# A change to a kernel

A Trainium2 kernel in Tile. Each change is traced through the code before it is run; then its result is given, and at the end why.

## The inputs

From the reference program:

~~~python
D_MODEL = 1024
BATCH = 1
SEQ = 512
DEPTH = 2
MIX_A = D_MODEL // 2
RET_HEADS = 4
RET_HEAD_DIM = (D_MODEL - MIX_A) // RET_HEADS
RET_WIDTH = RET_HEADS * RET_HEAD_DIM
IN_COLS = 2 * MIX_A + 4 * RET_WIDTH
CONV_WIDTH = 31
RET_CHUNK = 128
ROPE_BASE = 10000.0
S5_GROUP = 16
S5_GROUPS = D_MODEL // S5_GROUP
S5_STATE = 64
D_FF = 4 * D_MODEL
N_EVEN = (DEPTH + 1) // 2
N_ODD = DEPTH // 2
EPS = 1e-6
kernel_name = "hybrid_conv_retention_s5_adaln_encoder"
_drawn_inputs = setup_inputs
def setup_inputs(seed: int = 0) -> dict:
    key = jax.random.key(seed)
    ks = jax.random.split(key, 32)
    f32 = jnp.float32
    def nrm(k, shape, scale):
        return jax.random.normal(k, shape, f32) * scale
    P, G, Cg = S5_STATE, S5_GROUPS, S5_GROUP
    return {
        "x": nrm(ks[0], (BATCH, SEQ, D_MODEL), 1.0),
        "c": nrm(ks[1], (BATCH, D_MODEL), 1.0),
        "norm_g": 1.0 + nrm(ks[2], (DEPTH, 2, D_MODEL), 0.05),
        "ada_w": nrm(ks[3], (DEPTH, D_MODEL, 6 * D_MODEL), 0.5 * D_MODEL ** -0.5),
        "ada_b": nrm(ks[4], (DEPTH, 6 * D_MODEL), 0.02),
        "w_in": nrm(ks[5], (N_EVEN, D_MODEL, IN_COLS), D_MODEL ** -0.5),
        "conv_w": nrm(ks[6], (N_EVEN, CONV_WIDTH, MIX_A), CONV_WIDTH ** -0.5),
        "conv_b": nrm(ks[7], (N_EVEN, MIX_A), 0.02),
        "cln_g": 1.0 + nrm(ks[8], (N_EVEN, MIX_A), 0.05),
        "cln_b": nrm(ks[9], (N_EVEN, MIX_A), 0.02),
        "w_out": nrm(ks[10], (N_EVEN, MIX_A + RET_WIDTH, D_MODEL), (MIX_A + RET_WIDTH) ** -0.5),
        "s5_lam_re": -0.5 + nrm(ks[11], (N_ODD, 2, G, P), 0.01),
        "s5_lam_im": math.pi * jnp.arange(P, dtype=f32) + nrm(ks[12], (N_ODD, 2, G, P), 0.01),
        "s5_log_step": jax.random.uniform(ks[13], (N_ODD, 2, G), f32,
                                          math.log(1e-3), math.log(1e-1)),
        "s5_b_re": nrm(ks[14], (N_ODD, 2, G, P, Cg), (2 * Cg) ** -0.5),
        "s5_b_im": nrm(ks[15], (N_ODD, 2, G, P, Cg), (2 * Cg) ** -0.5),
        "s5_c_re": nrm(ks[16], (N_ODD, 2, G, Cg, P), 0.5),
        "s5_c_im": nrm(ks[17], (N_ODD, 2, G, Cg, P), 0.5),
        "s5_d": nrm(ks[18], (N_ODD, D_MODEL), 1.0),
        "w_glu_a": nrm(ks[19], (N_ODD, D_MODEL, D_MODEL), D_MODEL ** -0.5),
        "w_glu_b": nrm(ks[20], (N_ODD, D_MODEL, D_MODEL), D_MODEL ** -0.5),
        "w_fc1": nrm(ks[21], (DEPTH, D_MODEL, D_FF), D_MODEL ** -0.5),
        "w_fc2": nrm(ks[22], (DEPTH, D_FF, D_MODEL), D_FF ** -0.5),
        "norm_f": 1.0 + nrm(ks[23], (D_MODEL,), 0.05),
    }
def setup_inputs(seed=0):
    import zlib
    import numpy as np
    out = dict(_drawn_inputs(seed))
    spreads = {}
    factors = {'conv_b': 8.0,
     'cln_g': 7.474,
     'cln_b': 27.933,
     's5_lam_re': 200.0,
     's5_lam_im': 27.128,
     's5_log_step': 37.392,
     's5_b_re': 37.008,
     's5_b_im': 36.624,
     's5_c_re': 35.352,
     's5_c_im': 36.2}
    for name, (base, spread) in spreads.items():
        noise = np.random.default_rng([zlib.crc32(name.encode()), seed]).standard_normal(out[name].shape)
        drawn = base * np.exp(spread * noise) if base else spread * noise
        out[name] = jnp.asarray(drawn.astype(out[name].dtype))
    for name, factor in factors.items():
        out[name] = (out[name] * factor).astype(out[name].dtype)
    return out
~~~

## The kernel

This version passes the check below. Parts that the changes do not touch are left out, as marked.

~~~python
import math
import numpy as np
import concourse.bacc as bacc
import concourse.bass as bass
import concourse.tile as tile
from concourse import mybir
from contextlib import ExitStack
from concourse.bass_utils import run_bass_kernel_spmd as _run
F32 = mybir.dt.float32
F32R = mybir.dt.float32r
I32 = mybir.dt.int32
AF = mybir.ActivationFunctionType
ALU = mybir.AluOpType
MUL, ADD, SUB = ALU.mult, ALU.add, ALU.subtract
P = 128
S = 512
D = 1024
NT = D // P
FF = 4096
HEADS = 4
TAPS = 31
G = 64
L = 8
NK = S // L
EPS = 1e-6
def _units(w):
    k, m = w.shape
    v = w.reshape(k // 1024, 8, P, m // P, P)
    return np.ascontiguousarray(v.transpose(3, 0, 2, 1, 4)).reshape(m // P, k // 1024, P, 1024)
def _consts():
    half = 64
    inv = 10000.0 ** (-np.arange(0, P, 2, dtype=np.float64) / P)
    ang = np.arange(S, dtype=np.float64)[None, :] * inv[:, None]
    rope = np.empty((P, 2, S), np.float32)
    rope[:half, 0] = rope[half:, 0] = np.cos(ang)
    rope[:half, 1] = -np.sin(ang)
    rope[half:, 1] = np.sin(ang)
    gam = 1.0 - 2.0 ** (-5.0 - np.arange(HEADS, dtype=np.float64))
    dist = np.abs(np.arange(896)[None, :] - 384 - np.arange(P)[:, None]).astype(np.float64)
    dec = gam[None, :, None] ** dist[:, None, :] * P ** -0.5
    diag = np.zeros((16, G, 16), np.float32)
    diag[np.arange(16), :, np.arange(16)] = 1.0
# ... lines 43 to 51 left out
def _layout(i):
# ... lines 53 to 66 left out
    o["cvw"] = cw.reshape(P, 4 * TAPS)
    o["cvp"] = np.concatenate([f[n][0].reshape(4, P).T for n in ("conv_b", "cln_g", "cln_b")], axis=1)
    o["w_out"] = _units(f["w_out"][0])
    o["w_ga"] = _units(f["w_glu_a"][0])
    o["w_gb"] = _units(f["w_glu_b"][0])
# ... lines 72 to 74 left out
    for n in ("lam_re", "lam_im"):
        o[n] = f["s5_" + n][0].transpose(0, 2, 1).reshape(P, G)
    o["lstep"] = np.repeat(f["s5_log_step"][0][:, None, :], 64, axis=1).reshape(P, G)
    bc = [f["s5_" + n][0].transpose(0, 3, 1, 2) for n in ("c_re", "c_im")]
    bc += [f["s5_" + n][0].transpose(0, 2, 1, 3) for n in ("b_re", "b_im")]
    o["bc"] = np.stack(bc, axis=2).reshape(P, 4, 8, 128).transpose(2, 0, 1, 3)
    bt = np.stack([f["s5_" + n][0].transpose(3, 1, 0, 2).reshape(16, 16, 512) for n in ("b_re", "b_im")], axis=2)
    o["bt"] = np.repeat(bt.transpose(1, 0, 2, 3), 8, axis=1)
    o["dsk"] = np.broadcast_to(f["s5_d"][0].reshape(1, D), (16, D))
    o.update(_consts())
    return {k: np.ascontiguousarray(v) for k, v in o.items()}
def _fit(fn, lo, hi, deg):
    x = np.cos(np.pi * (np.arange(400) + 0.5) / 400) * (hi - lo) / 2 + (hi + lo) / 2
    return np.polynomial.Chebyshev.fit(x, fn(x), deg, domain=[lo, hi]).convert(
        kind=np.polynomial.Polynomial).coef
class Kern:
    def __init__(self, tc, a):
        self.tc, self.nc, self.a = tc, tc.nc, a
        self.bg = []
        self.debt = 0.0
        self.pin = False
        self.stack = ExitStack()
    def step(self, us):
        self.debt += us
        while self.debt > 0 and self.bg:
            try:
                c = next(self.bg[0])
                self.debt -= c
                self.spent = getattr(self, 'spent', 0) + c
            except StopIteration:
                self.bg.pop(0)
        if not self.bg:
            self.debt = 0.0
    def drain(self, until=None):
        while self.bg and (until is None or until in self.bg):
            self.step(1.0)
    def psum(self):
        return self.pp.tile([P, 512], F32, name="ps", tag="ps")
    def work(self, shape=(P, 512), dt=F32):
        return self.wk.tile(list(shape), dt, name="wk", tag="wk")
    def mm(self, out, lhsT, rhs, start=True, stop=True, **kw):
        i = self.nc.tensor.matmul(out, lhsT=lhsT, rhs=rhs, start=start, stop=stop, **kw)
        if self.pin:
            self.tc.keep_in_program_order(i)
        return i
    def load(self, out, src):
        self.tc.keep_in_program_order(self.nc.sync.dma_start(out, src))
    def load_unit(self, src):
        raw = self.raw.tile([P, 1024], F32, name="raw", tag="raw")
        self.load(raw, src)
        return raw
    def split_unit(self, raw):
        nc = self.nc
        hi = self.wh.tile([P, 1024], F32R, name="wh", tag="wh")
        lo = self.wl.tile([P, 1024], F32R, name="wl", tag="wl")
        nc.scalar.copy(hi, raw)
        nc.vector.tensor_tensor(lo, raw, hi.bitcast(F32), SUB)
        return hi, lo
    def unit(self, src):
        return self.split_unit(self.load_unit(src))
    def mm3(self, ps, w, k, x, first, last):
        hi, lo = w[0][:, k * P:(k + 1) * P], w[1][:, k * P:(k + 1) * P]
        self.mm(ps, hi, x[0], first, False)
        self.mm(ps, hi, x[1], False, False)
        self.mm(ps, lo, x[0], False, last)
    def gemm(self, srcs, xs, done, group=1, korder=range(8), pace=0.0):
        srcs = list(srcs)
        gs = group if isinstance(group, (list, tuple)) else [group]
        m = gi = 0
        while m < len(srcs):
            g = gs[min(gi, len(gs) - 1)]
            gi += 1
            part = srcs[m:m + g]
            ws = [self.unit(s) for s in part]
            pss = [self.psum() for _ in part]
            ks = list(korder)
            for n, k in enumerate(ks):
                for w, ps in zip(ws, pss):
                    self.mm3(ps, w, k, xs[k], n == 0, n == len(ks) - 1)
            for j, ps in enumerate(pss):
                done(m + j, ps)
                self.step(pace)
            m += len(part)
    def split(self, src, dst=None, tag=("hh", "hl")):
        nc = self.nc
        hi = self.hp.tile([P, 512], F32R, name=tag[0], tag=tag[0])
        lo = self.hp.tile([P, 512], F32R, name=tag[1], tag=tag[1])
        nc.scalar.copy(hi, src)
        nc.vector.tensor_tensor(lo, src, hi.bitcast(F32), SUB)
        return hi, lo
    def col_sums(self, ps, col, tiles):
        for b in range(4):
            for n, t in enumerate(tiles):
                self.mm(ps[:, col + b:col + b + 1], t[:, b * P:(b + 1) * P], self.one,
                        n == 0, n == len(tiles) - 1)
    def rsqrt(self, ps, n, scale):
        nc = self.nc
        v = self.sm.tile([P, 16], F32, name="rv", tag="rv")[:, :n]
        r = self.sm.tile([P, 16], F32, name="rr", tag="rr")[:, :n]
        t = self.sm.tile([P, 16], F32, name="rt", tag="rt")[:, :n]
        nc.vector.tensor_scalar(v, ps[:, :n], scale, EPS, MUL, ADD)
        nc.scalar.activation(t, v, AF.Sqrt)
        nc.vector.reciprocal(r, t)
        nc.vector.tensor_tensor(t, r, r, MUL)
        nc.vector.tensor_tensor(t, t, v, MUL)
        nc.vector.tensor_scalar(t, t, -0.5, 1.5, MUL, ADD)
        nc.vector.tensor_tensor(r, r, t, MUL)
        return r
    def bcast(self, ps, v):
        for b in range(4):
            self.mm(ps[:, b * P:(b + 1) * P], v[:, b:b + 1].broadcast_to([P, P]), self.ident)
    def add_sq(self, i, t):
        nc = self.nc
        if i == 0:
            self.ssq = self.acc.tile([P, 512], F32, name="ssq", tag="ssq")
            nc.scalar.activation(self.ssq, t, AF.Square)
        else:
            sq = self.work()
            nc.scalar.activation(sq, t, AF.Square)
            nc.vector.tensor_tensor(self.ssq, self.ssq, sq, ADD)
    def rstd(self):
        ps = self.psum()
        self.col_sums(ps, 0, [self.ssq])
        r = self.rsqrt(ps, 4, 1.0 / D)
        pb = self.psum()
        self.bcast(pb, r)
        return pb
    def norm_tile(self, i, pb, gs, sh, f32=False):
        nc = self.nc
        t = self.work()
        nc.vector.scalar_tensor_tensor(t, self.x[i], gs[:, i:i + 1], pb, MUL, MUL)
        if f32:
            h = self.work()
            nc.scalar.activation(h, t, AF.Identity, bias=sh[:, i:i + 1])
            return h
        hi = self.hp.tile([P, 512], F32R, name="hh", tag="hh")
        lo = self.hp.tile([P, 512], F32R, name="hl", tag="hl")
        nc.scalar.activation(hi, t, AF.Identity, bias=sh[:, i:i + 1])
        nc.vector.scalar_tensor_tensor(lo, t, sh[:, i:i + 1], hi.bitcast(F32), ADD, SUB)
        return hi, lo
    def ada_load(self, l, n):
        return [self.load_unit(self.a["adn"][l, n, h]) for h in range(2)]
    def ada_mm(self, blocks):
        ps = self.psum()
        for i, (l, n, raws) in enumerate(blocks):
            for h in range(2):
                for g in range(4):
                    self.mm(ps[32 * g:32 * g + 32, i * 256:(i + 1) * 256],
                            self.cT[:, 4 * h + g:4 * h + g + 1].broadcast_to([P, 32]),
                            raws[h][:, g * 256:(g + 1) * 256], h == 0, h == 1, tile_position=(0, 32 * g))
        w = 256 * len(blocks)
        row = self.sm.tile([P, 512], F32, name="adr", tag="adr")
        self.nc.scalar.copy(row[:, 0:w], ps[:, 0:w])
        for j in range(2 * len(blocks)):
            self.mm(ps[:, j:j + 1], row[:, j * P:(j + 1) * P], self.sel)
        return ps
    def ada_end(self, blocks, ps):
        nc = self.nc
        for i, (l, n, _) in enumerate(blocks):
            q = l * 48 + 2 * n
            nc.vector.tensor_tensor(self.mod[:, q:q + 2], ps[:, 2 * i:2 * i + 2], self.adab[:, q:q + 2], ADD)
            w, c = n // 4, 2 * (n % 4)
            if w in (1, 4):
                c += (2 * l + (w == 4)) * NT
                nc.vector.scalar_tensor_tensor(self.gs[:, c:c + 2], self.mod[:, q:q + 2], 1.0,
                                               self.ng[:, c:c + 2], ADD, MUL)
    def ada(self, blocks):
        self.ada_end(blocks, self.ada_mm(blocks))
    def ada_bg(self, l, ns):
        def get(n):
            return (l, n, self.ada_load(l, n))
        nxt = [get(n) for n in ns[:2]]
        for i in range(0, len(ns), 2):
            cur, nxt = nxt, []
            yield 0.0
            self.ada(cur)
            nxt = [get(n) for n in ns[i + 2:i + 4]]
            yield 0.3
    def modc(self, l, w):
        return self.mod[:, l * 48 + w * 8:l * 48 + w * 8 + 8]
    def gsc(self, l, w):
        return self.gs[:, (2 * l + w) * NT:(2 * l + w + 1) * NT]
    def mixer0(self):
        nc, tc, a = self.nc, self.tc, self.a
        with tc.tile_pool(name="mx", bufs=1) as mx:
            cvw = mx.tile([P, 4 * TAPS], F32, name="cvw")
            cvp = mx.tile([P, 12], F32, name="cvp")
            for i in range(8):
                self.add_sq(i, self.x[i])
            order = []
            for i in range(4):
                order += [a["w_av"][4 + i, 0], a["w_av"][i, 0]]
            def ld(n):
                return [(0, n, self.ada_load(0, n)), (0, n + 4, self.ada_load(0, n + 4))]
            cur = ld(0)
            pb = self.rstd()
            hs = []
            for n in range(4):
                self.ada(cur)
                for i in (2 * n, 2 * n + 1):
                    hs.append(self.norm_tile(i, pb, self.gsc(0, 0), self.modc(0, 0)))
                if n == 0:
                    ws = [self.unit(s) for s in order[:4]]
                    pss = [self.psum() for _ in ws]
                if n < 3:
                    cur = ld(n + 1)
                for k in (2 * n, 2 * n + 1):
                    for w, ps in zip(ws, pss):
                        self.mm3(ps, w, k, hs[k], k == 0, k == 7)
            self.load(cvw, a["cvw"])
            self.load(cvp, a["cvp"])
            mx2 = self.stack.enter_context(tc.tile_pool(name="mx2", bufs=1))
            rope = mx2.tile([P, 2, S], F32, name="rope")
            acc = [None] * 4
            sig = {}
            def conv(i, ap):
                ac = mx.tile([P, S], F32, name=f"cacc{i}", tag=f"cacc{i}")
                acc[i] = ac
                nc.scalar.activation(ac, ap[:, 0:S], AF.Identity, bias=cvp[:, i:i + 1],
                                     scale=cvw[:, i * TAPS:i * TAPS + 1])
                for t in range(1, TAPS):
                    nc.vector.scalar_tensor_tensor(ac, ap[:, t:t + S], cvw[:, i * TAPS + t:i * TAPS + t + 1],
                                                   ac, MUL, ADD)
                    yield 0.66
            def av_done(m, ps):
                i = m // 2
                if m % 2 == 0:
                    sg = self.work()
                    nc.scalar.activation(sg, ps, AF.Sigmoid)
                    sig[i] = sg
                    return
                ap = mx.tile([P, S + 30], F32, name="apad", tag="apad", bufs=2)
                nc.gpsimd.memset(ap[:, 0:15], 0.0)
                nc.gpsimd.memset(ap[:, S + 15:S + 30], 0.0)
                nc.vector.tensor_tensor(ap[:, 15:S + 15], ps, sig[i], MUL)
                self.bg.append(conv(i, ap))
            self.bg2 = self.ada_bg(0, list(range(8, 24)))
            def bg2():
                next(self.bg2, None)
            for m, ps in enumerate(pss):
                av_done(m, ps)
            self.gemm(order[4:], hs, lambda m, ps: (av_done(m + 4, ps), bg2()), pace=3.2)
            self.load(rope, a["k_rope"])
            qk = {}
            def rope_done(which):
                def f(m, ps):
                    t1 = self.work()
                    t2 = self.work()
                    sw = self.work()
                    nc.scalar.copy(sw[0:64], ps[64:128])
                    nc.scalar.copy(sw[64:128], ps[0:64])
                    nc.vector.tensor_tensor(t1, ps, rope[:, 0, :], MUL)
                    nc.vector.tensor_tensor(t2, sw, rope[:, 1, :], MUL)
                    r = mx2.tile([P, S], F32, name=f"{which}{m}", tag=f"{which}{m}")
                    nc.vector.tensor_tensor(r, t1, t2, ADD)
                    qk[which, m] = r
                    bg2()
                return f
            self.gemm([a["w_qk"][i, 0] for i in range(4)], hs, rope_done("q"), pace=2.6)
            self.gemm([a["w_qk"][4 + i, 0] for i in range(4)], hs, rope_done("k"), pace=2.6)
            vps = [self.psum() for _ in range(4)]
            for u in range(4):
                hi, lo = self.unit(a["w_v"][u])
                for kk in range(2):
                    k = 2 * u + kk
                    for t in range(4):
                        hh, hl = hs[k][0][:, t * P:(t + 1) * P], hs[k][1][:, t * P:(t + 1) * P]
                        wh, wl = hi[:, kk * 512:(kk + 1) * 512], lo[:, kk * 512:(kk + 1) * 512]
                        self.mm(vps[t], hh, wh, k == 0, False)
                        self.mm(vps[t], hh, wl, False, False)
                        self.mm(vps[t], hl, wh, False, k == 7)
                self.step(3.8)
                bg2()
            vt = []
            for t in range(4):
                v = mx2.tile([P, S], F32, name=f"v{t}", tag=f"v{t}")
                nc.scalar.copy(v, vps[t])
                vt.append(v)
            gt = {}
            def g_done(m, ps):
                sg = self.work()
                nc.scalar.activation(sg, ps, AF.Sigmoid)
                g = mx2.tile([P, S], F32, name=f"g{m}", tag=f"g{m}")
                nc.vector.tensor_tensor(g, ps, sg, MUL)
                gt[m] = g
            def load_dec(h):
                dec = mx2.tile([P, 896], F32, name="dec", tag="dec", bufs=3)
                self.load(dec, a["k_dec"][:, h, :])
                return dec
            decs = [load_dec(0), load_dec(1)]
            pm = {}
            rsq = []
            stat = self.psum()
            def scores(h):
                pm[h] = []
                dec = decs.pop(0)
                if h < 2:
                    decs.append(load_dec(h + 2))
                for j in range(4):
                    ps = self.psum()
                    self.mm(ps, qk["k", h][:, j * P:(j + 1) * P], qk["q", h])
                    t = mx2.tile([P, S], F32, name="pm", tag="pm", bufs=6)
                    nc.vector.tensor_tensor(t, ps, dec[:, (3 - j) * P:(3 - j) * P + S], MUL)
                    pm[h].append(t)
            def values(h):
                rp = self.psum()
                for j in range(4):
                    self.mm(rp, vt[j][:, h * P:(h + 1) * P], pm[h][j], j == 0, j == 3)
                sq = self.work()
                nc.scalar.activation(sq, rp, AF.Square)
                nc.vector.tensor_tensor(gt[h], rp, gt[h], MUL)
                self.col_sums(stat, 4 * h, [sq])
            def gate_unit(m):
                self.gemm([a["w_g"][m, 0]], hs, lambda _, ps: g_done(m, ps), pace=2.0)
            scores(0)
            for h in range(HEADS):
                gate_unit(h)
                if h < 3:
                    scores(h + 1)
                values(h)
                self.step(2.0)
                bg2()
            r = self.rsqrt(stat, 16, 1.0 / P)
            rs = []
            for h in range(HEADS):
                pb = self.psum()
                self.bcast(pb, r[:, 4 * h:4 * h + 4])
                nc.vector.tensor_tensor(gt[h], gt[h], pb, MUL)
                rs.append(self.split(gt[h]))
            self.drain()
            ps = self.psum()
            self.col_sums(ps, 0, acc)
            mean = self.sm.tile([P, 4], F32, name="mean", tag="mean")
            nc.vector.tensor_scalar(mean, ps[:, 0:4], 1.0 / 512, None, MUL)
            pm_ = self.psum()
            self.bcast(pm_, mean)
            sqs = []
            for i in range(4):
                nc.vector.tensor_tensor(acc[i], acc[i], pm_, SUB)
                sq = self.work()
                nc.scalar.activation(sq, acc[i], AF.Square)
                sqs.append(sq)
            ps = self.psum()
            self.col_sums(ps, 0, sqs)
            r = self.rsqrt(ps, 4, 1.0 / 512)
            pb = self.psum()
            self.bcast(pb, r)
            as_ = []
            for i in range(4):
                nc.vector.scalar_tensor_tensor(acc[i], acc[i], cvp[:, 4 + i:5 + i], pb, MUL, MUL)
                sg = self.work()
                nc.scalar.activation(sg, acc[i], AF.Sigmoid, bias=cvp[:, 8 + i:9 + i])
                nc.vector.scalar_tensor_tensor(acc[i], acc[i], cvp[:, 8 + i:9 + i], sg, ADD, MUL)
                as_.append(self.split(acc[i]))
            gate = self.modc(0, 2)
            def o_done(m, ps):
                xn = self.xp.tile([P, S], F32, name="x", tag="x")
                nc.vector.scalar_tensor_tensor(
                    xn.rearrange("p (j k) -> p k j", j=L), ps.rearrange("p (k j) -> p k j", j=L),
                    gate[:, m:m + 1], self.x[m].rearrange("p (k j) -> p k j", j=L), MUL, ADD)
                self.x[m] = xn
                self.add_sq(m, xn)
                bg2()
            self.gemm([a["w_out"][m, 0] for m in range(8)], as_ + rs, o_done, group=[4, 1],
                      korder=[4, 5, 6, 7, 0, 1, 2, 3])
            for _ in self.bg2:
                pass
            self.stack.pop_all().close()
    def mlp(self, l, pace=0.0, each=lambda n: None):
        nc, a = self.nc, self.a
        pb = self.rstd()
        hs = [self.norm_tile(i, pb, self.gsc(l, 1), self.modc(l, 3)) for i in range(8)]
        gate = self.modc(l, 5)
        for q in range(4):
            fs = []
            def f_done(m, ps):
                r = self.work()
                nc.scalar.activation(r, ps, AF.Relu)
                f = self.work()
                nc.scalar.activation(f, r, AF.Square)
                hi = self.fp.tile([P, 512], F32R, name="fh", tag="fh")
                lo = self.fp.tile([P, 512], F32R, name="fl", tag="fl")
                nc.scalar.copy(hi, f)
                nc.vector.tensor_tensor(lo, f, hi.bitcast(F32), SUB)
                fs.append((hi, lo))
                each(16 * q + m)
            self.gemm([a[f"fc1_{l}"][q * 8 + m, 0] for m in range(8)], hs, f_done,
                      group=[4, 1] if q == 0 else 1, pace=pace)
            def o_done(m, ps):
                nc.vector.scalar_tensor_tensor(self.x[m], ps, gate[:, m:m + 1], self.x[m], MUL, ADD)
                if q == 3:
                    self.add_sq(m, self.x[m])
                each(16 * q + 8 + m)
            self.gemm([a[f"fc2_{l}"][m, q] for m in range(8)], fs, o_done, pace=pace)
    def ops(self):
        V = self.nc.vector
        cost = [0.0]
        def charge(o):
            n = 1
            for d in o.shape[1:]:
                n *= d
            cost[0] += 0.07 + n / 960.0
        def take():
            c, cost[0] = cost[0], 0.0
            return c
        def tt(o, x, y, op=MUL):
            V.tensor_tensor(o, x, y, op)
            charge(o)
        def ts(o, x, s1, s2=None, op0=MUL, op1=None):
            V.tensor_scalar(o, x, s1, s2, op0, op1 if op1 is not None else (ADD if s2 is not None else ALU.bypass))
            charge(o)
        def stt(o, x, s, y, op0, op1):
            V.scalar_tensor_tensor(o, x, s, y, op0, op1)
            charge(o)
        def cp(o, x):
            V.tensor_copy(o, x)
            charge(o)
        def cmul(orr, oi, ar, ai, br, bi, t1, t2):
            tt(t1, ar, br)
            tt(t2, ai, bi)
            tt(orr, t1, t2, SUB)
            tt(t1, ar, bi)
            tt(t2, ai, br)
            tt(oi, t1, t2, ADD)
        return tt, ts, stt, cp, cmul, take
    def s5_powers(self, w1, w2, fr, fi, wo):
        nc, tc, a = self.nc, self.tc, self.a
        V = nc.vector
        tt, ts, stt, cp, cmul, take = self.ops()
        cnt = [0]
        def small():
            cnt[0] += 1
            return pa.tile([P, G], F32, name=f"s{cnt[0]}", tag=f"s{cnt[0]}")
        def wide():
            return pa.tile([P, 512], F32, name="wd", tag="wd", bufs=4)
        with tc.tile_pool(name="pa", bufs=1) as pa:
            t1, t2, t3, t4, t5 = (small() for _ in range(5))
            lr, li, dt, ph = small(), small(), small(), small()
            sgn = pa.tile([P, 1], F32, name="sgn")
            ki = pa.tile([P, G], I32, name="ki")
# ... lines 515 to 518 left out
            yield 0.0
            ts(lr, lr, -1e-4, None, ALU.min)
            MAGIC = 12582912.0
            ecoef = _fit(np.exp, -0.36, 0.36, 7)
            def exp(o, x):
                ts(t1, x, -150.0, 150.0, ALU.max, ALU.min)
                ts(t2, t1, float(np.float32(1 / math.log(2))), MAGIC, MUL, ADD)
                ts(t2, t2, MAGIC, None, SUB)
                c1 = 0.693359375
                stt(t1, t2, -c1, t1, MUL, ADD)
# ... lines 529 to 532 left out
                for d in range(5, 0, -1):
                    stt(t3, t3, float(ecoef[d]), t1, ADD, MUL)
                ts(t3, t3, float(ecoef[0]), None, ADD)
                yield take()
                ts(t2, t2, -252.0, 252.0, ALU.max, ALU.min)
                ts(t4, t2, 0.5, MAGIC, MUL, ADD)
                ts(t4, t4, MAGIC, None, SUB)
                tt(t2, t2, t4, SUB)
                yield take()
# ... lines 542 to 554 left out
            def parts(v, bits):
                res = []
                for _ in range(3):
                    e = math.floor(math.log2(abs(v)))
                    q = 2.0 ** (e - bits + 1)
                    p = math.floor(v / q) * q
                    res.append(p)
                    v -= p
                return res + [v]
# ... lines 564 to 585 left out
            pr = pa.tile([P, 9, G], F32, name="pr")
            pi = pa.tile([P, 9, G], F32, name="pi")
# ... lines 588 to 620 left out
            def unit(r, i):
                tt(t1, r, r)
                tt(t2, i, i)
                tt(t1, t1, t2, ADD)
                ts(t1, t1, -0.5, 1.5, MUL, ADD)
                tt(r, r, t1)
                tt(i, i, t1)
            def square(r, i):
                tt(t1, r, r)
                tt(t2, i, i)
                stt(i, i, 2.0, r, MUL, MUL)
                tt(r, t1, t2, SUB)
# ... lines 633 to 643 left out
            lo_r = pa.tile([P, G, 8], F32, name="lor")
            lo_i = pa.tile([P, G, 8], F32, name="loi")
            up_r = pa.tile([P, G, 8], F32, name="upr")
            up_i = pa.tile([P, G, 8], F32, name="upi")
# ... lines 648 to 688 left out
            B = 8
# ... lines 690 to 701 left out
    def s5_matrices(self, pl):
        nc, tc, a = self.nc, self.tc, self.a
        tt, ts, stt, cp, cmul, take = self.ops()
        w1 = pl.tile([P, 512], F32, name="w1")
        w2 = pl.tile([P, 512], F32, name="w2")
        fri = pl.tile([P, 2, G], F32, name="fri")
        wori = pl.tile([P, 2, G, 8], F32, name="wori")
# ... lines 709 to 711 left out
        B = 8
        with tc.tile_pool(name="pb", bufs=1) as pb_:
            def tl(n, shape, bufs=2):
                return pb_.tile([P] + shape, F32, name=n, tag=n, bufs=bufs)
            def load(h):
                gh = slice(h * 4, h * 4 + 4)
                pb = tl("pb", [2, 512])
                bt = tl("bt", [2, 512])
                for r in range(2):
                    nc.gpsimd.dma_start(pb[:, r, :], self.d_pw[r:r + 1, :, gh, :].rearrange(
                        "o j g q -> o j (g q)").broadcast_to([16, 8, 512]))
                nc.gpsimd.dma_start(bt, a["bt"][h])
                return pb, bt
            def load_bc(b):
                bc = tl("bc", [4, B, 16])
                nc.gpsimd.dma_start(bc.rearrange("p r g c -> p r (g c)"), a["bc"][b])
                return bc
# ... lines 729 to 793 left out
            zz = [pb_.tile([16, G, 16], F32, name=f"z{n}", tag=t, bufs=2)
# ... lines 795 to 813 left out
    def s5(self):
        nc, tc, a = self.nc, self.tc, self.a
        B = 8
        N = B * 66
        tiles = dict(bufs=1, reuse_waits="tile")
        def pin(i):
            return tc.keep_in_program_order(i)
        def tt(*args):
            pin(nc.vector.tensor_tensor(*args))
        with tc.tile_pool(name="s5", **tiles) as sp:
            def load(b):
                gsl = slice(b * B, (b + 1) * B)
                wi = sp.tile([P, B, 2, P], F32, name="wi", tag="wi", bufs=2)
                cs = sp.tile([P, 2, B, NK], F32, name="cs", tag="cs", bufs=2)
                t = sp.tile([P, B, P], F32, name="tt", tag="tt", bufs=2)
                e = sp.tile([P, B, 2, P], F32, name="e", tag="e", bufs=2)
                self.load(wi, self.d_wi[:, gsl])
                self.load(cs.rearrange("p r g k -> p r (g k)"), self.d_tab[b])
                self.load(t, self.d_t[:, gsl])
                self.load(e, self.d_e[:, gsl])
                return wi, e, t, cs
            sr = sp.tile([P, 2, B, 66], F32, name="sr")
            nc.gpsimd.memset(sr, 0.0)
            dcys = []
            for n in range(2):
                d = sp.tile([P, B, 66], F32, name=f"dcy{n}")
                nc.gpsimd.memset(d, 0.0)
                dcys.append(d)
            def decays(b):
                d = dcys[b % 2]
                m = self.m8[:, b * B:(b + 1) * B].rearrange("p (g o) -> p g o", o=1)
                nc.scalar.copy(d[0:64, :, 1:66], m[0:64].broadcast_to([64, B, 65]))
                nc.scalar.copy(d[64:128, :, 0:65], m[64:128].broadcast_to([64, B, 65]))
# ... lines 847 to 849 left out
            for i in range(8):
                h = self.norm_tile(i, pb, self.gsc(1, 0), self.modc(1, 0), f32=True)
                nc.scalar.dma_start(self.d_h[i], h)
                u = self.hp.tile([P, B, NK], F32, name="hl", tag="hl")
# ... lines 854 to 858 left out
            def inputs(b):
                wi = mats[b][0]
                sps = [self.psum(), self.psum()]
                for r in range(2):
                    for g in range(B):
                        self.mm(sps[r][:, g * NK:(g + 1) * NK], wi[:, g, r, :], us[b][:, g, :])
                return sps
            def scan(b, sps):
# ... lines 867 to 874 left out
                for r in range(2):
                    xt = sp.tile([P, 2 + N], F32, name="xt", tag=f"xt{r}", bufs=1)
# ... lines 877 to 882 left out
                for r in range(2):
                    w1, w2 = self.work(), self.work()
                    tt(p3(w1), xs[r], cc, MUL)
                    tt(p3(w2), xs[1 - r], ss, MUL)
                    o = sp.tile([P, B, NK], F32, name="hx", tag=f"hx{r}", bufs=2)
                    tt(o, p3(w1), p3(w2), SUB if r == 0 else ADD)
                    hx.append(o)
                return hx
            zraw, zs = {}, []
            def outputs(b, hx):
                _, e, t, _ = mats.pop(b)
                yp = self.psum()
                for g in range(B):
                    o = yp[:, g * NK:(g + 1) * NK]
                    self.mm(o, t[:, g, :], us[b][:, g, :], True, False)
                    self.mm(o, e[:, g, 0, :], hx[0][:, g, :], False, False)
                    self.mm(o, e[:, g, 1, :], hx[1][:, g, :], False, True)
                zy = self.work()
                pin(nc.scalar.activation(zy, yp, AF.Gelu_apprx_tanh))
                dv = self.d_z[b].rearrange("(g c) (i k) -> i c g k", g=B, i=L)
                for i in range(8):
                    nc.scalar.dma_start(dv[i], p3(zy)[16 * i:16 * i + 16])
                z = self.hp.tile([P, 512], F32R, name="hl", tag="hl")
                nc.gpsimd.dma_start(z.bitcast(F32), self.d_z[b])
                zraw[b] = z
            def halves(b):
                lo = zraw.pop(b)
                hi = self.hp.tile([P, 512], F32R, name="hh", tag="hh")
                pin(nc.scalar.copy(hi, lo.bitcast(F32)))
                tt(lo, lo.bitcast(F32), hi.bitcast(F32), SUB)
                zs.append((hi, lo))
            gate = self.modc(1, 2)
            keep = {}
            def done(n, ps):
                m = n // 2
                if n % 2 == 0:
                    sg = self.work()
                    nc.scalar.activation(sg, ps, AF.Sigmoid)
                    keep[m] = sg
                    return
                t = self.work()
                nc.vector.tensor_tensor(t, ps, keep.pop(m), MUL)
                nc.vector.scalar_tensor_tensor(self.x[m], t, gate[:, m:m + 1], self.x[m], MUL, ADD)
                self.add_sq(m, self.x[m])
            srcs = []
            for m in range(8):
                srcs += [a["w_gb"][m, 0], a["w_ga"][m, 0]]
            U, LAG = 4, 2
            raws = [self.load_unit(s) for s in srcs[:U]]
            ws, pss = [], []
            def glu(b, ws, pss):
                for w, ps in zip(ws, pss):
                    self.mm3(ps, w, b, zs[b], b == 0, b == 7)
            sps = inputs(0)
            self.pin = True
            for b in range(8):
# ... lines 939 to 945 left out
                if b >= LAG:
                    if not pss:
                        pss = [self.psum() for _ in ws]
                    halves(b - LAG)
                    glu(b - LAG, ws, pss)
                outputs(b, hx)
                if b + 2 < 8:
                    mats[b + 2] = load(b + 2)
        self.pin = False
        self.bg.append(self.ada_bg(1, list(range(12, 24))))
        with tc.tile_pool(name="wx", **tiles) as wx:
            w2, p2 = [], []
            for n in range(3):
                raw = self.load_unit(srcs[U + n])
                hi = wx.tile([P, 1024], F32R, name=f"wxh{n}")
                lo = wx.tile([P, 1024], F32R, name=f"wxl{n}")
                nc.scalar.copy(hi, raw)
                nc.vector.tensor_tensor(lo, raw, hi.bitcast(F32), SUB)
                w2.append((hi, lo))
            p2 = [self.psum() for _ in w2]
            for b in range(8 - LAG, 7):
                halves(b)
# ... lines 968 to 970 left out
            halves(7)
            glu(7, ws, pss)
            glu(7, w2, p2)
            for n, ps in enumerate(pss + p2):
                done(n, ps)
            k = U + len(w2)
            self.gemm(srcs[k:], zs, lambda n, ps: done(n + k, ps), pace=0.25)
            self.drain()
    def run(self, out):
        nc, tc, a = self.nc, self.tc, self.a
        PS, DR = bass.MemoryType.PSUM, bass.MemoryType.DRAM
        with tc.tile_pool(name="cst", bufs=1) as cst, \
                tc.tile_pool(name="xp", bufs=10) as self.xp, \
                tc.tile_pool(name="hp", bufs=8) as self.hp, \
                tc.tile_pool(name="raw", bufs=7) as self.raw, \
                tc.tile_pool(name="wh", bufs=4) as self.wh, \
                tc.tile_pool(name="wl", bufs=4) as self.wl, \
                tc.tile_pool(name="wk", bufs=8) as self.wk, \
                tc.tile_pool(name="acc", bufs=1) as self.acc, \
                tc.tile_pool(name="sm", bufs=2) as self.sm, \
                tc.tile_pool(name="dr", bufs=1, space=DR) as dr, \
                tc.tile_pool(name="pp", bufs=8, space=PS) as self.pp:
            def ct(name, shape):
                return cst.tile(shape, F32, name=name)
            self.one = ct("one", [P, 1])
            self.sel = ct("sel", [P, 1])
            nc.gpsimd.memset(self.one, 1.0)
            nc.gpsimd.memset(self.sel, 0.0)
            for g in range(4):
                nc.gpsimd.memset(self.sel[32 * g:32 * g + 1], 1.0)
            self.cT = ct("cT", [P, NT])
            cs = ct("cs", [P, NT])
            nc.sync.dma_start(self.cT, a["cT"])
            nc.scalar.activation(cs, self.cT, AF.Sigmoid)
            nc.vector.tensor_tensor(self.cT, self.cT, cs, MUL)
            self.x = []
            for i in range(8):
                x = self.xp.tile([P, S], F32, name="x", tag="x")
                nc.sync.dma_start(x, a["x"][i])
                self.x.append(x)
            self.ident = ct("ident", [P, P])
            self.ng = ct("ng", [P, 32])
            self.nf = ct("nf", [P, NT])
            self.adab = ct("adab", [P, 96])
            self.mod = ct("mod", [P, 96])
            self.gs = ct("gs", [P, 32])
            self.m8 = ct("m8", [P, G])
            nc.sync.dma_start(self.ident, a["k_id"])
            nc.sync.dma_start(self.ng, a["ng"])
            nc.sync.dma_start(self.adab, a["adab"])
            nc.sync.dma_start(self.nf, a["nf"])
            self.d_tab = dr.tile([8, P, 2, 512], F32, name="d_tab")
            self.d_pw = dr.tile([2, 8, G, P], F32, name="d_pw")
            self.d_e = dr.tile([P, G, 2, P], F32, name="d_e")
            self.d_wi = dr.tile([P, G, 2, P], F32, name="d_wi")
            self.d_kr = dr.tile([16, P, P], F32, name="d_kr")
            self.d_kk = dr.tile([16, G, 240], F32, name="d_kk")
            self.d_t = dr.tile([P, G, P], F32, name="d_t")
            self.d_h = dr.tile([8, P, 512], F32, name="d_h")
            self.d_z = dr.tile([8, P, 512], F32, name="d_z")
            self.mixer0()
            with tc.tile_pool(name="fp", bufs=8, side="right") as self.fp, tc.tile_pool(name="pl", bufs=1) as pl:
                self.bg.append(self.s5_matrices(pl))
                ada = self.ada_bg(1, list(range(12)))
                self.mlp(0, 3.4, lambda n: n % 4 == 3 and next(ada, None))
                for _ in ada:
                    pass
                print("left", len(self.bg), self.debt)
                s0 = self.spent
                self.drain()
                print("spent", s0, self.spent)
            self.s5()
            with tc.tile_pool(name="fp", bufs=8, side="right") as self.fp:
                self.mlp(1)
            pb = self.rstd()
            for i in range(8):
                o = self.work()
                nc.vector.scalar_tensor_tensor(o, self.x[i], self.nf[:, i:i + 1], pb, MUL, MUL)
                (nc.sync if i % 2 else nc.scalar).dma_start(out[i], o)
def build(body, arrays, out_shape, out_name="out"):
    nc = bacc.Bacc("TRN2", target_bir_lowering=False, num_devices=1)
    args = {n: nc.dram_tensor(n, v.shape, mybir.dt.from_np(v.dtype), kind="ExternalInput").ap()
            for n, v in arrays.items()}
    out = nc.dram_tensor(out_name, out_shape, F32, kind="ExternalOutput").ap()
    with tile.TileContext(nc, schedule_with_timeline_sim=True) as tc:
        body(tc, args, out)
    r = _run(nc, [arrays], core_ids=[0])
    return r.results[0][out_name]
def kernel(**inputs):
    arrays = _layout(inputs)
    o = build(lambda tc, a, out: Kern(tc, a).run(out), arrays, (NT, P, S))
    o = o.reshape(D, L, NK).transpose(2, 1, 0).reshape(1, S, D)
    return np.ascontiguousarray(o)
~~~

## The check

Each version is built for the chip and then run in the instruction-level simulator with its race detector on. The run must end, and the outputs must be finite and agree with the reference within bounds. A version can fail by a data race, a semaphore race, a deadlock, NaN or inf, wrong values, a read of memory that it has not written, or a refusal by the build. The simulator fills memory that was never written with NaN and refuses most reads of bytes that still belong to an earlier tile. Tile gives a tile its slot at its first write; tiles of one tag take their slots in the order in which the code first writes them, while other ready work may be reordered; a deadlock over slots is found when the kernel is built.

## Change 1, to the kernel above

~~~diff
--- before.py
+++ after.py
@@ -92,6 +92,7 @@
         self.tc, self.nc, self.a = tc, tc.nc, a
         self.bg = []
         self.debt = 0.0
+        self.fill = []
         self.pin = False
         self.stack = ExitStack()
     def step(self, us):
@@ -193,11 +194,19 @@
             nc.scalar.activation(sq, t, AF.Square)
             nc.vector.tensor_tensor(self.ssq, self.ssq, sq, ADD)
     def rstd(self):
+        fill, self.fill = self.fill, []
+        done = []
+        if fill:
+            done.append(self.ada_mm(fill[0]))
         ps = self.psum()
         self.col_sums(ps, 0, [self.ssq])
         r = self.rsqrt(ps, 4, 1.0 / D)
+        if fill:
+            done.append(self.ada_mm(fill[1]))
         pb = self.psum()
         self.bcast(pb, r)
+        for d in done:
+            self.ada_end(*d)
         return pb
     def norm_tile(self, i, pb, gs, sh, f32=False):
         nc = self.nc
@@ -225,11 +234,11 @@
         w = 256 * len(blocks)
         row = self.sm.tile([P, 512], F32, name="adr", tag="adr")
         self.nc.scalar.copy(row[:, 0:w], ps[:, 0:w])
+        return blocks, ps, row
+    def ada_end(self, blocks, ps, row):
+        nc = self.nc
         for j in range(2 * len(blocks)):
             self.mm(ps[:, j:j + 1], row[:, j * P:(j + 1) * P], self.sel)
-        return ps
-    def ada_end(self, blocks, ps):
-        nc = self.nc
         for i, (l, n, _) in enumerate(blocks):
             q = l * 48 + 2 * n
             nc.vector.tensor_tensor(self.mod[:, q:q + 2], ps[:, 2 * i:2 * i + 2], self.adab[:, q:q + 2], ADD)
@@ -239,7 +248,7 @@
                 nc.vector.scalar_tensor_tensor(self.gs[:, c:c + 2], self.mod[:, q:q + 2], 1.0,
                                                self.ng[:, c:c + 2], ADD, MUL)
     def ada(self, blocks):
-        self.ada_end(blocks, self.ada_mm(blocks))
+        self.ada_end(*self.ada_mm(blocks))
     def ada_bg(self, l, ns):
         def get(n):
             return (l, n, self.ada_load(l, n))
@@ -250,6 +259,8 @@
             self.ada(cur)
             nxt = [get(n) for n in ns[i + 2:i + 4]]
             yield 0.3
+    def ada_fill(self, l, n):
+        self.fill = [[(l, n + i, self.ada_load(l, n + i))] for i in range(2)]
     def modc(self, l, w):
         return self.mod[:, l * 48 + w * 8:l * 48 + w * 8 + 8]
     def gsc(self, l, w):
@@ -281,6 +292,7 @@
                 for k in (2 * n, 2 * n + 1):
                     for w, ps in zip(ws, pss):
                         self.mm3(ps, w, k, hs[k], k == 0, k == 7)
+            del cur
             self.load(cvw, a["cvw"])
             self.load(cvp, a["cvp"])
             mx2 = self.stack.enter_context(tc.tile_pool(name="mx2", bufs=1))
@@ -308,7 +320,7 @@
                 nc.gpsimd.memset(ap[:, S + 15:S + 30], 0.0)
                 nc.vector.tensor_tensor(ap[:, 15:S + 15], ps, sig[i], MUL)
                 self.bg.append(conv(i, ap))
-            self.bg2 = self.ada_bg(0, list(range(8, 24)))
+            self.bg2 = self.ada_bg(0, list(range(8, 22)))
             def bg2():
                 next(self.bg2, None)
             for m, ps in enumerate(pss):
@@ -386,12 +398,38 @@
                 self.col_sums(stat, 4 * h, [sq])
             def gate_unit(m):
                 self.gemm([a["w_g"][m, 0]], hs, lambda _, ps: g_done(m, ps), pace=2.0)
+            as_ = []
+            def ln_mean():
+                pm_ = self.psum()
+                for i in range(4):
+                    self.mm(pm_, self.mean.broadcast_to([P, P]), acc[i], i == 0, i == 3)
+                sqs = []
+                for i in range(4):
+                    nc.vector.tensor_tensor(acc[i], acc[i], pm_, SUB)
+                    self.add_sq(i, acc[i])
+            def ln_norm():
+                ps = self.psum()
+                self.col_sums(ps, 0, [self.ssq])
+                r = self.rsqrt(ps, 4, 1.0 / 512)
+                pb = self.psum()
+                self.bcast(pb, r)
+                for i in range(4):
+                    nc.vector.scalar_tensor_tensor(acc[i], acc[i], cvp[:, 4 + i:5 + i], pb, MUL, MUL)
+                    sg = self.work()
+                    nc.scalar.activation(sg, acc[i], AF.Sigmoid, bias=cvp[:, 8 + i:9 + i])
+                    nc.vector.scalar_tensor_tensor(acc[i], acc[i], cvp[:, 8 + i:9 + i], sg, ADD, MUL)
+                    as_.append(self.split(acc[i]))
             scores(0)
             for h in range(HEADS):
                 gate_unit(h)
+                if h == 1:
+                    self.drain()
+                    ln_mean()
                 if h < 3:
                     scores(h + 1)
                 values(h)
+                if h == 2:
+                    ln_norm()
                 self.step(2.0)
                 bg2()
             r = self.rsqrt(stat, 16, 1.0 / P)
@@ -401,31 +439,6 @@
                 self.bcast(pb, r[:, 4 * h:4 * h + 4])
                 nc.vector.tensor_tensor(gt[h], gt[h], pb, MUL)
                 rs.append(self.split(gt[h]))
-            self.drain()
-            ps = self.psum()
-            self.col_sums(ps, 0, acc)
-            mean = self.sm.tile([P, 4], F32, name="mean", tag="mean")
-            nc.vector.tensor_scalar(mean, ps[:, 0:4], 1.0 / 512, None, MUL)
-            pm_ = self.psum()
-            self.bcast(pm_, mean)
-            sqs = []
-            for i in range(4):
-                nc.vector.tensor_tensor(acc[i], acc[i], pm_, SUB)
-                sq = self.work()
-                nc.scalar.activation(sq, acc[i], AF.Square)
-                sqs.append(sq)
-            ps = self.psum()
-            self.col_sums(ps, 0, sqs)
-            r = self.rsqrt(ps, 4, 1.0 / 512)
-            pb = self.psum()
-            self.bcast(pb, r)
-            as_ = []
-            for i in range(4):
-                nc.vector.scalar_tensor_tensor(acc[i], acc[i], cvp[:, 4 + i:5 + i], pb, MUL, MUL)
-                sg = self.work()
-                nc.scalar.activation(sg, acc[i], AF.Sigmoid, bias=cvp[:, 8 + i:9 + i])
-                nc.vector.scalar_tensor_tensor(acc[i], acc[i], cvp[:, 8 + i:9 + i], sg, ADD, MUL)
-                as_.append(self.split(acc[i]))
             gate = self.modc(0, 2)
             def o_done(m, ps):
                 xn = self.xp.tile([P, S], F32, name="x", tag="x")
@@ -435,10 +448,11 @@
                 self.x[m] = xn
                 self.add_sq(m, xn)
                 bg2()
-            self.gemm([a["w_out"][m, 0] for m in range(8)], as_ + rs, o_done, group=[4, 1],
-                      korder=[4, 5, 6, 7, 0, 1, 2, 3])
-            for _ in self.bg2:
-                pass
+                if m == 4:
+                    for _ in self.bg2:
+                        pass
+                    self.ada_fill(0, 22)
+            self.gemm([a["w_out"][m, 0] for m in range(8)], as_ + rs, o_done, group=[4, 1])
             self.stack.pop_all().close()
     def mlp(self, l, pace=0.0, each=lambda n: None):
         nc, a = self.nc, self.a
@@ -465,6 +479,8 @@
                 if q == 3:
                     self.add_sq(m, self.x[m])
                 each(16 * q + 8 + m)
+                if q == 3 and m == 5 and l == 0:
+                    self.ada_fill(1, 10)
             self.gemm([a[f"fc2_{l}"][m, q] for m in range(8)], fs, o_done, pace=pace)
     def ops(self):
         V = self.nc.vector
@@ -952,7 +968,7 @@
                 if b + 2 < 8:
                     mats[b + 2] = load(b + 2)
         self.pin = False
-        self.bg.append(self.ada_bg(1, list(range(12, 24))))
+        self.bg.append(self.ada_bg(1, list(range(12, 22))))
         with tc.tile_pool(name="wx", **tiles) as wx:
             w2, p2 = [], []
             for n in range(3):
@@ -974,8 +990,10 @@
             for n, ps in enumerate(pss + p2):
                 done(n, ps)
             k = U + len(w2)
-            self.gemm(srcs[k:], zs, lambda n, ps: done(n + k, ps), pace=0.25)
+            self.gemm(srcs[k:14], zs, lambda n, ps: done(n + k, ps), pace=0.25)
             self.drain()
+            self.ada_fill(1, 22)
+            self.gemm(srcs[14:], zs, lambda n, ps: done(n + 14, ps))
     def run(self, out):
         nc, tc, a = self.nc, self.tc, self.a
         PS, DR = bass.MemoryType.PSUM, bass.MemoryType.DRAM
@@ -994,6 +1012,8 @@
                 return cst.tile(shape, F32, name=name)
             self.one = ct("one", [P, 1])
             self.sel = ct("sel", [P, 1])
+            self.mean = ct("mean", [P, 1])
+            nc.gpsimd.memset(self.mean, 1.0 / 512)
             nc.gpsimd.memset(self.one, 1.0)
             nc.gpsimd.memset(self.sel, 0.0)
             for g in range(4):
@@ -1031,8 +1051,8 @@
             self.mixer0()
             with tc.tile_pool(name="fp", bufs=8, side="right") as self.fp, tc.tile_pool(name="pl", bufs=1) as pl:
                 self.bg.append(self.s5_matrices(pl))
-                ada = self.ada_bg(1, list(range(12)))
-                self.mlp(0, 3.4, lambda n: n % 4 == 3 and next(ada, None))
+                ada = self.ada_bg(1, list(range(10)))
+                self.mlp(0, 3.4, lambda n: n % 6 == 5 and next(ada, None))
                 for _ in ada:
                     pass
                 print("left", len(self.bg), self.debt)
~~~

### Trace

1. The diff, hunk by hunk.
 - `__init__`: new list `self.fill`.
 - `rstd`: up to two `ada_mm` calls interleaved, then `ada_end` on each. Tags `ps`, `adr`.
 - `ada_mm` / `ada_end`: the `self.sel` matmuls move into `ada_end`, and `row` is handed over.
 - `ada`: unpacks the tuple.
 - `ada_fill`: loads four `raw` tiles.
 - `mixer0`: `del cur`, `bg2` range 8..21, `ln_mean` at h=1, `ln_norm` at h=2 (tags `ps`, `wk`, `ssq`, `hh`, `hl`), old LN block removed, default `korder`, fill(0,22) at m=4.
 - `mlp`: fill(1,10) at q=3, m=5, l=0.
 - `s5`: range 12..21, gemm cut at 14, fill(1,22).
 - `run`: constant `self.mean`; `ada` range 10, called at n%6==5.

2. Is every modulation column written before it is read? Layer 0 has n 0..7 in the opening loop, 8..21 in `bg2`, 22 and 23 in the fill. A pair costs two `next` calls (one yield of 0.0, one of 0.3), so seven pairs need 14. Before `w_out` there are 4 (order[4:]) + 4 (q) + 4 (k) + 4 (v) + 4 (heads) = 20. Gate `modc(0, 2)` is n 8..11, present. Blocks 22 and 23 belong to `modc(0, 5)`. They are written inside the `rstd` that opens `mlp(0)`, before any `o_done`.

3. Layer 1: calls at n = 5, 11, ..., 59 are ten, and five pairs need ten. The tenth, at q=3 fc2 m=3, runs the last `ada` and loads nothing. The fill at m=5 (n=61) adds 10 and 11, part of `modc(1, 2)`, read only in the `done` of `s5`. Their writer is the next `rstd`. That call sits in left-out lines 847 to 849, before `norm_tile(i, pb, ...)` takes its `pb`; the printed lines allow no other source of `pb`. Then 12..21 come from `bg` and are drained, and 22, 23 from the fill consumed by the `rstd` of `mlp(1)`. The final `rstd` finds the list empty.

4. Can four held `raw` tiles starve the 7 slots? At m=4 of `w_out`, `bg2` is exhausted, so the fill holds 4 and units 5, 6, 7 rotate through 3, each released by its own split. In `mlp(0)`, units 6 and 7 remain. In `s5`, `self.drain()` comes before the fill and units 14, 15 follow. No cycle arises. `del cur` drops a local that no later line names.

5. `rstd` with fill: PSUM tiles are ada A, ps, ada C, pb, so four of eight. `adr` has two slots and rows A and C use both; nothing between asks for a third. `ada_end` overwrites columns 0 and 1 of its own bank after `row` has copied 0:256, a dependence that Tile tracks per tile. The Trainium skill (PSUM) says a `first_mm` clears bits over bank × quadrants but no data. Here each accumulation in that bank has ended, and the ssq sums use another bank. One-block fills give w=256, j=0..1, q=48l+2n, which match.

6. LN values. `self.mm(pm_, self.mean.broadcast_to([P, P]), acc[i], i == 0, i == 3)` gives out[m, n] = sum over k of acc[k, n]/512, over four 128-row tiles: the mean over 512 channels, on all partitions. `self.mean` is memset to 1/512 in `run` before `mixer0`. The moving operand is 512 columns fp32 and the output one bank. `ssq` then holds the sum of four squares; `col_sums` adds the partitions with `self.one`, scaled by 1/512. Same variance as before. `ssq` has one slot: the x sums were consumed by the first `rstd`, the LN sums by `ln_norm`, and `o_done` m=0 starts a new one. In order.

7. Is `acc` finished at h=1? All four `conv` generators were appended by `av_done` before the q projection, and `self.drain()` empties `bg`. Every tap is thus in program order before `ln_mean`.

8. The sharp question: `hp` has 8 slots for each of `hh` and `hl`, and `hs` fills all of them. `ln_norm` at h=2 calls `self.split(acc[i])`, which asks for a slot of `hs[0]`, while `gate_unit(3)`, later in the code, still reads every `hs`. Overwriting is excluded, since the slot's release waits for all accessors, the later matmuls included. So the split must wait for work written after it. Does that work depend on the split? `gate_unit(3)` needs `raw`, `wh`, `wl`, one `ps`, one `wk` and its own `g3`. The `ps` tiles of `ln_norm` are freed by `rsqrt` and by four vector ops on `acc`; the `wk` tile `sg` is freed by a vector op before the split. No `raw`, `wh`, `wl`, `ps` or `wk` tile waits for `hh` or `hl`, and `self.pin` is False, so those matmuls are not held to program order. The pinned loads are DMAs only, and `ln_norm` issues none. Ready work may pass the blocked copies, and the engine queues are filled in that scheduled order.

9. A like case tests that reasoning: `pm` has 6 slots, yet `scores(h + 1)` writes four more before `values(h)` frees the first four. The third write already waits on later-written matmuls in the same way. With the new code at h=1 the PSUM demand is stat, the tile of `gate_unit(1)`, `pm_` (freed by four subtractions), four score tiles and rp: eight of eight. At h=2, `ln_norm` takes two after rp. The first-write order of `hh` is as_ then rs, and neither needs the other. This closes too.

10. Removed block: the rs splits now follow the as_ splits, and `as_ + rs` keeps the row order of `w_out`, so the default `korder` only changes summation order. `rr` slots: the LN r is read by `bcast` before stat's r needs it; two slots serve.

11. `s5` gemms: k=7, so indices 7..13, then 14 and 15 through `done(n + 14, ps)`. Even 14 sets `keep[7]`, 15 pops it. `keep[3]` from index 6 is popped at 7. Good.

12. Space: a [P, 1] constant comes in, while two `mean` slots leave `sm`. No growth worth a sum.

13. Weighing: the riskiest new access is the write of `hh`/`hl` in `ln_norm` over slots that `gate_unit(3)` still reads. It is closed by the release waiting on all readers and by `gate_unit(3)` needing none of the split's results. Left over is the left-out position of `rstd` in `s5` and the builder's handling of that wait. The forecast is a pass.

Verdict before the run: it passes the check (chance of passing: 87 in 100).

### Result

The version passed the check.

## Why change 1 passed

A near version deadlocked:

~~~text
DeadlockException: Deadlock detected!
Tile raw_2007 (needed by I-2008, InstDMACopy from kernel.py::122) is waiting for a slot of tag 'raw' (without tag= or offset=, a tile's tag is its name) of pool 'raw' (bufs=7); all of that tag's slots are held by raw_1993, raw_1995, raw_1997, raw_1999, raw_2001, raw_2003, raw_2005.
If the tiles on a line above must be live at the same time, raise bufs= for their tag or give some of them another tag.
  line 1080, in kernel: o = build(lambda tc, a, out: Kern(tc, a).run(out), arrays, (NT, P, S))
  line 1074, in build: with tile.TileContext(nc, schedule_with_timeline_sim=True) as tc:
~~~

From that version to this one (the hunks that bear on the fault; 4 others are left out):

~~~diff
--- before.py
+++ after.py
@@ -260,6 +260,6 @@
             nxt = [get(n) for n in ns[i + 2:i + 4]]
             yield 0.3
-    def ada_fill(self, l, ns):
-        self.fill = [[(l, n + i, self.ada_load(l, n + i)) for i in range(2)] for n in ns]
+    def ada_fill(self, l, n):
+        self.fill = [[(l, n + i, self.ada_load(l, n + i))] for i in range(2)]
     def modc(self, l, w):
         return self.mod[:, l * 48 + w * 8:l * 48 + w * 8 + 8]
@@ -451,5 +452,5 @@
                     for _ in self.bg2:
                         pass
-                    self.ada_fill(0, (20, 22))
+                    self.ada_fill(0, 22)
             self.gemm([a["w_out"][m, 0] for m in range(8)], as_ + rs, o_done, group=[4, 1])
             self.stack.pop_all().close()
@@ -480,5 +481,5 @@
                 each(16 * q + 8 + m)
                 if q == 3 and m == 5 and l == 0:
-                    self.ada_fill(1, (8, 10))
+                    self.ada_fill(1, 10)
             self.gemm([a[f"fc2_{l}"][m, q] for m in range(8)], fs, o_done, pace=pace)
     def ops(self):
@@ -992,5 +993,5 @@
             self.gemm(srcs[k:14], zs, lambda n, ps: done(n + k, ps), pace=0.25)
             self.drain()
-            self.ada_fill(1, (20, 22))
+            self.ada_fill(1, 22)
             self.gemm(srcs[14:], zs, lambda n, ps: done(n + 14, ps))
     def run(self, out):
~~~

The easiest place to break is the seven-slot `raw` tag. `ada_fill` loads tiles whose only readers sit in the later `rstd`. Here `self.fill = [[(l, n + i, self.ada_load(l, n + i))] for i in range(2)]` makes two one-block entries, 2 × 2 = 4 tiles. Three slots remain, so units 5, 6 and 7 of `w_out` can load, split and release.

The near version's nested list made 2 × 2 × 2 = 8 loads. Its message fits: seven holders from raw_1993 to raw_2005, spaced by two with only a DMA between, and raw_2007 waiting as the eighth. The message does not name the call. `self.ada_fill(0, (20, 22))` is likely, being the first.

`ada_mm(fill[0])` reads only the first four tiles, so reordering might seem to free them. Its `ps` tile, however, comes after those of units 5 to 7 in first-write order. Those units need `raw` tiles behind raw_2007, and `load` keeps the DMAs in program order. That closes the cycle.

The slot limit is from the message, the first-write order from the stated check, and the link through `ps` is read from the code. The build stopped, so no program existed for a chip.

The trace in hindsight. The forecast was right. Step 4 decided it: four held tiles against seven slots, with units 5, 6, 7 (then 6, 7, then 14, 15) rotating through three. The recounts agree: 14 `next` calls against 20 available, ten calls at n = 5 to 59. Step 13 ranked the `hh`/`hl` write above the `raw` hold, though the near run shows the latter had little room. Step 8 did not follow first-write order within `ps`; followed, the order holds, because both `ln_norm` tiles are written without needing `hh` or `hl`. Step 3 rested on a left-out `rstd` call in `s5`. The pass settles that doubt and the wait in step 8 for the check, not for a chip (not run).

To carry over. When a change preloads tiles for a later consumer, count all that are held against the tag's slots. Then check whether the consumer's own output tile stands behind intervening work that needs the same tag.
